# A change to a kernel

A Trainium2 kernel in raw Bass. Each change is traced through the code before it is run; then its result is given, and at the end why.

## The inputs

From the reference program:

~~~python
D_MODEL = 1024
BATCH = 1
SEQ = 512
DEPTH = 2
N_META = 16
POOL_WIDTH = D_MODEL // 2
POOL_WINDOWS = (2, 4, 8, 16)
POOL_GROUPS = len(POOL_WINDOWS)
POOL_GROUP_DIM = POOL_WIDTH // POOL_GROUPS
N_HEADS = 8
QK_NOPE_DIM = 64
QK_ROPE_DIM = 32
QK_HEAD_DIM = QK_NOPE_DIM + QK_ROPE_DIM
V_HEAD_DIM = 64
MLA_WIDTH = N_HEADS * V_HEAD_DIM
KV_LORA_RANK = 256
Q_LORA_RANK = 768
ROPE_THETA = 10000.0
NORM_EPS = 1e-6
Q_BLOCK = 128
MASK_VALUE = -1e30
IN_SPLITS = (POOL_WIDTH, POOL_WIDTH, Q_LORA_RANK, KV_LORA_RANK, QK_ROPE_DIM, MLA_WIDTH, D_MODEL, D_MODEL)
D_IN = sum(IN_SPLITS)
IN_SPLIT_POINTS = tuple(int(v) for v in np.cumsum(IN_SPLITS)[:-1])
DEPTH_2 = 1
N_ATTN_HEADS = 8
SUB_HEAD_DIM = 64
V_HEAD_DIM_2 = 2 * SUB_HEAD_DIM
ATTN_WIDTH = N_ATTN_HEADS * V_HEAD_DIM_2
LAMBDA_BASE = 0.8
LAMBDA_AMP = 0.6
LAMBDA_RATE = 0.3
LRU_WIDTH = 1024
LRU_BLOCKS = 8
LRU_BLOCK_DIM = LRU_WIDTH // LRU_BLOCKS
CONV_WIDTH = 4
CONV_PAD_LEFT = (CONV_WIDTH - 1) // 2
LRU_C = 8.0
def setup_inputs(seed=0):
    out = dict(first_inputs(seed))
    for name, value in second_inputs(seed + 1).items():
        if name != "x":
            out[name + "_2"] = value
    return out
def setup_inputs(seed=0):
    import zlib
    import numpy as np
    out = dict(_drawn_inputs(seed))
    spreads = {}
    factors = {'norm_gain': 3.384,
     'pool_scale': 7.432,
     'q_a_norm_gain': 8.0,
     'kv_a_norm_gain': 8.0,
     'q_norm_gain': 8.0,
     'k_norm_gain': 8.0,
     'b_gates_2': 47.126,
     'q_norm_gain_2': 24.272,
     'k_norm_gain_2': 12.934,
     'attn_subln_gain_2': 109.695,
     'lru_ba_2': 200.0,
     'lru_bi_2': 200.0,
     'norm2_gain_2': 9.779,
     'b_group_router_2': 34.634,
     'b_expert_router_2': 44.8,
     'norm1_gain_2': 3.254,
     'lambda_q1_2': 6.163,
     'lambda_k1_2': 5.797,
     'lambda_k2_2': 5.626,
     'conv_w_2': 27.728,
     'conv_b_2': 64.0,
     'lru_wa_2': 45.512,
     'lru_wi_2': 43.408,
     'lru_lambda_2': 41.824,
     'w_lru_o_2': 8.0}
    for name, (base, spread) in spreads.items():
        noise = np.random.default_rng([zlib.crc32(name.encode()), seed]).standard_normal(out[name].shape)
        drawn = base * np.exp(spread * noise) if base else spread * noise
        out[name] = __import__('jax').numpy.asarray(drawn.astype(out[name].dtype))
    for name, factor in factors.items():
        out[name] = (out[name] * factor).astype(out[name].dtype)
    return out
~~~

## The kernel

This version passes the check below. Parts that the changes do not touch are left out, as marked.

~~~python
import math
from contextlib import ExitStack
import numpy as np
import concourse.bass as bass
from concourse import mybir
from concourse.alu_op_type import AluOpType as ALU
F32 = mybir.dt.float32
I32 = mybir.dt.int32
F32R = mybir.dt.float32r
U32 = mybir.dt.uint32
ACT = mybir.ActivationFunctionType
AX = mybir.AxisListType
P = 128
D = 1024
DC = D // P
SEQ = 512
META = 16
T = META + SEQ
HALF = T // 2
LAYERS = 2
HEADS = 8
NOPE, ROPE, VD = 64, 32, 64
QK = NOPE + ROPE
QR, KVR = 768, 256
QC, KC = QR // P, KVR // P
POOLW = 512
PG = POOLW // P
# ... lines 28 to 39 left out
ACCS = 4
K_IDENT, K_MASK, K_ROT2, K_ROT1, K_FREQ, K_META, K_CNT = 0, 128, 256, 384, 416, 417, 433
K_BD = K_CNT + PG * PAD
# ... lines 43 to 53 left out
S = SEQ
QT = S // P
# ... lines 56 to 66 left out
def constants():
# ... lines 68 to 74 left out
    for m in range(ROPE):
        k = m + 16 if m < 16 else m - 16
        t[NOPE + k, K_ROT1 + m] = -1.0 if m < 16 else 1.0
    freq = (10000.0 ** (-(np.arange(16, dtype=np.float32) / np.float32(16)).astype(np.float64))).astype(np.float32)
    t[NOPE:QK, K_FREQ] = np.tile(freq, 2)
    t[:, K_META:K_META + META] = np.arange(META)
    for g in range(PG):
# ... lines 82 to 100 left out
class Counts:
    def __init__(self, known=None):
        self.known = known
# ... lines 104 to 106 left out
    def mark(self, sem, label=None, by=1):
        self.value[sem.name] = self.value.get(sem.name, 0) + by
        if label is not None:
            assert (sem.name, label) not in self.marks, label
            self.marks[sem.name, label] = (self.inside and self.inside[0], self.value[sem.name])
    def enter(self, loop, index, trips):
        self.inside = (loop, index)
        self.trips[loop] = trips
        self.begun = dict(self.value)
    def leave(self):
        loop = self.inside[0]
        for name, v in self.value.items():
            start = self.begun.get(name, 0)
            if v > start:
                self.start[loop, name], self.per[loop, name] = start, v - start
                self.value[name] = start + (v - start) * self.trips[loop]
        self.inside = None
    def _value(self, name, loop, v, back):
        if loop is None:
            return v
        per = self.known.per[loop, name]
        if self.inside and self.inside[0] == loop:
            return self.inside[1] * per + (v - back * per)
        return v + (self.known.trips[loop] - 1) * per
    def at(self, sem, label, back=0):
        if self.known is None:
            return 1
        loop, v = self.known.marks[sem.name, label]
        return self._value(sem.name, loop, v, back)
    def in_pass(self, sem, label, index):
        if self.known is None:
            return 1
        loop, v = self.known.marks[sem.name, label]
        return index * self.known.per[loop, sem.name] + v
    def now(self, sem):
# ... lines 142 to 148 stand in the diff
        def sb(name, shape, dt=F32):
            return ctx.enter_context(nc.sbuf_tensor(name, shape, dt))
        def sb_split(name, shape):
            with nc.sbuf_tensor(name + "_split", shape, F32R) as split:
                pass
            return sb(name, shape), split
        def sem(name):
            return ctx.enter_context(nc.semaphore(name))
        ring, ring_split = sb_split("ring", [P, SLOTS, SLOT_F])
        hres = sb("hres", [P, DC, T])
        h = sb("h", [P, DC, T])
        upad, upad_split = sb_split("upad", [P, PG, PAD + T])
        zp, zp_split = sb_split("zp", [P, PG, T])
        latent = sb("latent", [P, QC + KC, T])
        krope = sb("krope", [P, 2, T])
        qk, qk_split = sb_split("qk", [P, 2 * HEADS, T])
        v, v_split = sb_split("v", [P, NT, HEADS * VD])
        work, work_split = sb_split("work", [P, DC, T])
        gate = sb("gate", [P, 2, T])
        o = sb("o", [P, PG, T])
        trig = sb("trig", [P, 2, T])
        const = sb("const", [P, K_END])
        ones = sb("ones", [P, P])
        vecs = sb("vecs", [P, LAYERS * LV])
        lv = sb("lv", [P, LV])
        small = sb("small", [P, 16])
        vec2 = sb("vec2", [P, V_END])
        half_bias = sb("half_bias", [P, V_LM - V_BG])
        lamt = sb("lamt", [P, 4 * SUB])
# ... lines 178 to 188 left out
        qT, kT = qk[:, 0:HEADS, :], qk[:, HEADS:, :]
# ... lines 190 to 194 left out
        cosT, sinT = trig[NOPE:QK, 0, :], trig[NOPE:QK, 1, :]
# ... lines 196 to 204 left out
        m_up = [zp_split[:, c, :] if c < PG else upad_split[:, c - PG, PAD:] for c in range(DC)]
# ... lines 206 to 209 left out
        rot1 = const[NOPE:QK, K_ROT1:K_ROT1 + ROPE]
        xr = hres[:, :, META:T]
# ... lines 212 to 217 left out
        gelu = [zp[:, c, 0:S] if c < PG else o[:, c - PG, 0:S] for c in range(DC)]
        tmp = [v[:, i, :] for i in range(NT)]
        probs2 = [[gate[:, c, 0:S] for c in range(2)], [krope[:, c, 0:S] for c in range(2)],
# ... lines 221 to 234 left out
        R = o[:, :, :].rearrange("p c t -> p (c t)")
# ... lines 236 to 240 left out
        dve_evacuated = sem("dve_evacuated")
        act_made = sem("act_made")
        dve_made = sem("dve_made")
        pool_made = sem("pool_made")
# ... lines 245 to 251 left out
        stored = sem("stored")
# ... lines 253 to 264 left out
        held = sem("held")
        def rows(w, c0, c1):
            return w[:, c0:c1].rearrange("(k p) n -> p k n", p=P)
        def layer_granules(layer):
            w = a["w_in"][layer]
            return [
                ("cq0", rows(w, C_Q, C_Q + 512)), ("cq1", rows(w, C_Q + 512, C_Q + 1024)),
                ("u", rows(w, C_U, C_U + 512)),
                ("kvb", rows(a["w_kv_b"][layer], 0, HEADS * (NOPE + VD))),
# ... lines 274 to 288 left out
        START = {"rope": KC * HEADS * (NOPE + VD)}
# ... lines 290 to 303 left out
        background = ([("z", i) for i in range(PG)] + [("pg", i) for i in range(PG)]
                      + [x for m in range(DC) for x in (("gp", m), ("yp", m))])
        items = [(hd, i) for hd in range(HEADS) for i in range(NT)]
# ... lines 307 to 310 left out
        def gate_uses():
# ... lines 312 to 315 left out
            order += [("zm", c) for c in range(PG)] + [("gm", m) for m in range(DC)]
# ... lines 317 to 321 left out
        items2 = [(hd, i) for hd in range(HEADS) for i in range(QT)]
# ... lines 323 to 329 left out
        JOBS_A = ([(("c", j), f"cq{j // 4}", j % 4) for j in range(2, QC + KC)]
                  + [(("u", j), "u", j) for j in range(PG)])
        JOBS_C = ([(("zm", j), "zm", j) for j in range(2, PG)] + [(("gm", m), f"gm{m // 4}", m % 4) for m in range(DC)]
# ... lines 333 to 339 left out
        def _(sp):
            sp.dma_start(const[:, :], a["const"]).then_inc(const_loaded, 16)
            sp.dma_start(krope[NOPE:QK, 0, META:T].bitcast(I32),
                         a["positions"].to_broadcast([ROPE, SEQ])).then_inc(const_loaded, 16)
            sp.wait_ge(pool_made, at(pool_made, "vrows"))
            for l in range(LAYERS):
                r = LV * l
                for name, r0, k, m in (("norm_gain", 0, DC, P), ("q_a_norm_gain", 8, QC, P),
                                       ("kv_a_norm_gain", 14, KC, P), ("pool_scale", 16, PG, P),
                                       ("q_norm_gain", 20, 1, QK), ("k_norm_gain", 21, 1, QK)):
                    sp.dma_start(vrows[r + r0:r + r0 + k, 0:m],
                                 a[name][l].rearrange("(k m) -> k m", k=k)).then_inc(vec_loaded, 16)
                    mark(vec_loaded, None, 16)
            for name, r0, k in (("norm1_gain_2", V_N1, DC), ("norm2_gain_2", V_N2, DC), ("b_gates_2", V_BG, 16),
# ... lines 354 to 359 left out
                sp.dma_start(vrows2[r0:r0 + k, :], src).then_inc(vec_loaded, 16)
                mark(vec_loaded, None, 16)
            for name, r0 in (("q_norm_gain_2", V_QN), ("k_norm_gain_2", V_KN)):
                for sub in range(2):
                    sp.dma_start(vrows2[r0:r0 + 1, SUB * sub:SUB * sub + SUB], a[name]).then_inc(vec_loaded, 16)
                    mark(vec_loaded, None, 16)
            for i, name in enumerate(("lambda_q1_2", "lambda_k1_2", "lambda_q2_2", "lambda_k2_2")):
                sp.dma_start(lamt[:, i * SUB:(i + 1) * SUB], a[name].to_broadcast([P, SUB])).then_inc(vec_loaded, 16)
                mark(vec_loaded, None, 16)
            with nc.allow_non_contiguous_dma(reason="narrow router weights"):
                sp.dma_start(router[:, :, 0:GROUPS], a["w_group_router_2"][0].rearrange("(k p) n -> p k n", p=P))\
                    .then_inc(vec_loaded, 16)
                sp.dma_start(router[:, :, GROUPS:], a["w_expert_router_2"][0].rearrange("(k p) n -> p k n", p=P))\
                    .then_inc(vec_loaded, 16)
            sp.dma_start(router_bias[:, 0:GROUPS], a["b_group_router_2"].to_broadcast([P, GROUPS]))\
                .then_inc(vec_loaded, 16)
            sp.dma_start(router_bias[:, GROUPS:], a["b_expert_router_2"].to_broadcast([P, EXPERTS]))\
                .then_inc(vec_loaded, 16)
            mark(vec_loaded, "vectors", 64)
            with sp.Fori(0, LAYERS) as layer:
                n.enter("layer", layer, LAYERS)
                for i, (name, src) in enumerate(layer_granules(layer)):
                    slot = PLACE1[i]
                    before = [x for x, place in zip(LAST1[:i], PLACE1) if place == slot]
                    last = before[-1] if before else [x for x, place in zip(LAST1, PLACE1) if place == slot][-1]
                    sp.wait_ge(w_free[slot], at(w_free[slot], ("used", last), back=not before))
                    sp.sem_inc(held, 1)
                    sp.dma_start(weight(name), src).then_inc(w_loaded[slot], 16)
                    if name == "kvb":
                        sp.dma_start(weight("rope"), rows(a["w_in"][layer], C_ROPE, C_ROPE + ROPE))\
# ... lines 390 to 398 left out
            for name in GRANULES2:
                slot = shapes1[name][0]
                last, in_slot[slot] = in_slot[slot], name
                sp.wait_ge(w_free[slot], at(w_free[slot], ("used", last)))
                if name == "lru":
                    for kind, x in enumerate(("lru_wa_2", "lru_wi_2")):
                        for d in range(DIRS):
                            at_ = 16 * kind + 8 * d
                            sp.dma_start(weight(name)[:, at_:at_ + 8, :],
                                         a[x][0, d].rearrange("b d e -> d b e")).then_inc(w_loaded[slot], 16)
                    mark(w_loaded[slot], name, 64)
                else:
                    sp.dma_start(weight(name), w2[name]).then_inc(w_loaded[slot], 16)
                    mark(w_loaded[slot], name, 16)
                if name == "q0":
                    sp.wait_ge(dve_made, at(dve_made, ("qr", HEADS - 1)))
                    sp.dma_start(trig[:, :, 0:S], a["rotary"]).then_inc(const_loaded, 16)
                    mark(const_loaded, "rotary", 48)
            for i in range(QT):
                sp.wait_ge(act_evacuated, at(act_evacuated, ("h_tok", i)))
                sp.dma_start(h_rows[i * P:(i + 1) * P, :], h_tok[:, i, :]).then_inc(h_stored, 16)
            def expert_weights(expert, over, kinds=("gate", "up", "down")):
                for x in kinds:
                    name = x + over
                    slot = shapes1[name][0]
                    sp.wait_ge(w_free[slot], at(w_free[slot], ("used", name), back=1) if over else
                               expert + at(w_free[slot], ("used", in_slot[slot])))
                    sp.sem_inc(held, 1)
                    sp.dma_start(weight(name), a[f"w_expert_{x}_2"][0, expert].rearrange("(k p) n -> p k n", p=P))\
                        .then_inc(w_loaded[slot], 16)
                    mark(w_loaded[slot], (name, "alone") if isinstance(expert, int) else name, 16)
            expert_weights(0, "", ("gate", "up"))
            with sp.Fori(0, EXPERTS - 1) as e:
                n.enter("expert weights", e, EXPERTS - 1)
                expert_weights(e + 1, "", ("gate", "up"))
                expert_weights(e, "", ("down",))
                n.leave()
            expert_weights(EXPERTS - 1, "", ("down",))
            sp.wait_ge(dve_made, at(dve_made, "over"))
            tiles = sp.value_load(over_i[0:1, 0:1], min_val=0, max_val=OVER)
            with sp.If(tiles > 0):
                with sp.Fori(0, tiles) as k:
                    n.enter("over", k, 1)
                    expert_weights(sp.value_load(over_i[0:1, bass.ds(k + 1, 1)], min_val=0, max_val=EXPERTS - 1), "+")
                    n.leave()
            for i in range(QT):
# ... lines 445 to 454 stand in the diff
            def accumulator(label, reader):
                slot = len(jobs) % ACCS
                if len(jobs) >= ACCS:
                    before, by = jobs[-ACCS]
                    pe.wait_ge(by, at(by, before))
                    pe.sem_inc(held, 1)
                jobs.append((label, reader))
                n.slots[label] = slot
                return acc[:, slot, :, :]
            def done(ins, label):
                ins.then_inc(psum_filled, 1)
                mark(psum_filled, label)
            def drained():
                last = {by.name: (before, by) for before, by in jobs[-ACCS:]}
                for before, by in last.values():
                    pe.wait_ge(by, at(by, before))
                jobs.clear()
            def loaded(name):
                slot = shapes1[name][0]
                pe.wait_ge(w_loaded[slot], at(w_loaded[slot], name))
            def used(ins, name):
                slot = shapes1[name][0]
                ins.then_inc(w_free[slot], 1)
                mark(w_free[slot], ("used", name))
            def free(name):
                slot = shapes1[name][0]
                pe.drain().then_inc(w_free[slot], 1)
                mark(w_free[slot], ("used", name))
            def product(label, reader, lhs, rhs, rows_=P, at_row=0, before=None):
                dst = accumulator(label, reader)
                for k, w in enumerate(lhs):
                    if before:
                        before(k)
# ... lines 488 to 493 left out
            def product_split(label, reader, name, j, up, low, before=None):
                dst = accumulator(label, reader)
                pe.wait_ge(dve_made, at(dve_made, ("wlow",) + label))
                pe.sem_inc(held, 1)
                w1, w0 = w_up[job_no[label] % 2], columns(name, j, ring_split)
                for k in range(DC):
                    if before:
                        before(k)
# ... lines 502 to 508 left out
            for slot in range(SLOTS):
                pe.sem_inc(w_free[slot], LAYERS * 3)
# ... lines 511 to 520 left out
            pe.wait_ge(pool_made, at(pool_made, "vrows"))
# ... lines 522 to 527 left out
            pe.wait_ge(pool_made, at(pool_made, "ones"))
            with pe.Fori(0, LAYERS) as layer:
                n.enter("layer", layer, LAYERS)
                chunk = lambda x: (lambda k: x[:, k, :])
                product("ss_h", act_evacuated, [ones[:, :]] * DC, chunk(latent),
                        before=lambda k: pe.wait_ge(squared, at(squared, ("sq", k), back=1)))
# ... lines 534 to 537 left out
                for name, c0, kinds in (("cq0", 0, 4), ("cq1", 4, 4)):
                    loaded(name)
                    for j in range(kinds):
                        c = c0 + j
                        if c < 2:
                            product(("c", c), act_evacuated,
                                    [weight(name)[:, k, j * P:(j + 1) * P] for k in range(DC)], chunk(h),
                                    before=h_ready if c == 0 else None)
                        else:
                            product_split(("c", c), act_evacuated, name, j, h_up, h_low,
                                          before=h_split if c == 2 else None)
                    free(name)
                loaded("u")
                for j in range(PG):
# ... lines 552 to 558 left out
                product("rope", dve_evacuated, [weight("rope")[:, k, :] for k in range(DC)], chunk(h),
                        rows_=ROPE, at_row=NOPE)
                pe.wait_ge(dve_evacuated, at(dve_evacuated, "rope"))
                product("rotk", dve_evacuated, [rot1], lambda k: krope[NOPE:QK, 0, :],
                        rows_=ROPE, at_row=NOPE)
                wkv = weight("kvb").rearrange("p k (h c) -> p k h c", h=HEADS)
                pe.wait_ge(dve_made, at(dve_made, ("cn", QC + KC - 1)))
                for i, (t0, nt) in enumerate(TILES):
                    dst = accumulator(("v", i), act_evacuated)
                    for k in range(KC):
                        ins = nc.tensor.matmul(dst[0:nt, 0, :], ckv[:, k, t0:t0 + nt], wkv[:, k, :, NOPE:],
                                               start=(k == 0), stop=(k == KC - 1))
                    done(ins, ("v", i))
                def k_head(hd):
                    product(("k", hd), act_evacuated, [wkv[:, k, hd, 0:NOPE] for k in range(KC)],
                            chunk(ckv), rows_=NOPE)
# ... lines 575 to 589 left out
                def rotq(hd):
                    pe.wait_ge(dve_made, at(dve_made, ("qn", hd)))
                    product(("rotq", hd), dve_evacuated, [rot1], lambda k: qT[NOPE:QK, hd, :],
                            rows_=ROPE, at_row=NOPE)
                for hd in range(HEADS + 2):
                    if hd < HEADS:
# ... lines 596 to 598 left out
                        if hd == HEADS - 1:
# ... lines 600 to 603 left out
                    if 1 <= hd <= HEADS:
                        kss(hd - 1)
                        qss(hd - 1)
                    if 2 <= hd < HEADS:
                        rotq(hd - 2)
                def scores(s):
# ... lines 610 to 614 left out
                    for c0 in range(0, t0 + nt, 512):
                        c1 = min(c0 + 512, t0 + nt)
                        ins = nc.tensor.matmul(dst[0:nt, c0:c1], qT[0:QK, hd, t0:t0 + nt],
                                               kT[0:QK, hd, c0:c1], start=True, stop=True)
# ... lines 619 to 641 left out
                def back(x):
                    kind, m = x
                    if kind == "z":
# ... lines 645 to 648 left out
                        if m == PG - 1:
                            free("z")
                    elif kind == "pg":
                        if m == 0:
                            loaded("pg")
                        pe.wait_ge(dve_made, at(dve_made, ("mixed", m)))
                        product(x, dve_evacuated, [weight("pg")[:, m, :]], lambda k: upad[:, m, PAD:])
                        if m == PG - 1:
# ... lines 657 to 665 left out
                    else:
                        if m == 0:
                            loaded("pup")
                            pe.wait_ge(dve_evacuated, at(dve_evacuated, ("pg", PG - 1)))
                        product(x, dve_evacuated, [weight("pup")[:, k, m * P:(m + 1) * P] for k in range(PG)],
# ... lines 671 to 674 left out
                for s in range(STEPS):
# ... lines 676 to 679 left out
                    if s < 2:
                        rotq(HEADS - 2 + s)
# ... lines 682 to 686 left out
                for c in range(PG):
# ... lines 688 to 690 left out
                    else:
                        product_split(("zm", c), dve_evacuated, "zm", c, h_up, h_low,
                                      before=(lambda k: pe.wait_ge(dve_made, at(dve_made, ("hlow2", k))))
# ... lines 694 to 696 left out
                for m in range(DC):
# ... lines 698 to 703 left out
                    if m == 0:
                        pe.wait_ge(dve_made, at(dve_made, ("og", PG - 1)))
                    product(("ym", m), dve_evacuated,
                            [weight("mup")[:, k, m * P:(m + 1) * P] for k in range(PG)], chunk(o))
                free("mup")
                free("gm1")
                for m in range(DC):
# ... lines 711 to 713 left out
                    product_split(("out", m), dve_evacuated, g, m % 4, m_up, m_low,
                                  before=(lambda k: pe.wait_ge(dve_made, at(dve_made, ("mlow", k))))
# ... lines 716 to 720 left out
            def product2(label, reader, lhs, rhs, before=None):
                dst = accumulator(label, reader)
                for k, w in enumerate(lhs):
                    if before:
                        before(k)
                    ins = nc.tensor.matmul(dst[:, 0, :], w, rhs(k), start=(k == 0), stop=(k == len(lhs) - 1))
                done(ins, label)
            def projection(label, reader, name, j, rhs, before=None):
                if j == 0:
                    loaded(name)
                product2(label, reader, [weight(name)[:, k, j * P:(j + 1) * P] for k in range(DC)], rhs, before)
# ... lines 732 to 734 left out
            product2("ss_1", act_evacuated, [ones[:, :]] * DC, lambda k: latent[:, k, META:T],
                     before=lambda k: pe.wait_ge(squared, at(squared, ("sq", k))))
# ... lines 737 to 742 left out
            for c in range(2 * DC + 2):
                if c < 2 * DC:
                    name = ("q0", "q1", "k0", "k1")[c // 4]
                    projection(("qk", c), act_evacuated, name, c % 4, on_h2,
                               before=(lambda k: pe.wait_ge(dve_made, at(dve_made, ("h1", k)))) if c == 0 else None)
# ... lines 748 to 801 left out
            def lru(u):
                d, c = lru_units[u]
                if d == 0:
                    pe.wait_ge(pool_made, at(pool_made, ("conv", c)))
# ... lines 806 to 811 left out
            for m in range(DC):
# ... lines 813 to 818 left out
                projection(("ya", m), dve_evacuated, f"ao{m // 4}", m % 4, lambda k: q2[:, k, :],
                           before=(lambda k: pe.wait_ge(dve_made, at(dve_made, ("on", k)))) if m == 0 else None)
# ... lines 821 to 823 left out
            for m in range(DC):
                projection(("gl", m), act_evacuated, f"gl{m // 4}", m % 4, on_h2)
                projection(("yl", m), dve_evacuated, f"lo{m // 4}", m % 4, lambda k: gelu[k],
                           before=(lambda k: pe.wait_ge(dve_made, at(dve_made, ("lru_y", k)))) if m == 0 else None)
            for m in range(DC):
                projection(("out2", m), dve_evacuated, f"xo{m // 4}", m % 4, lambda k: merged[:, k, :],
                           before=(lambda k: pe.wait_ge(dve_made, at(dve_made, ("mg2", k)))) if m == 0 else None)
            product2("ss_2", act_evacuated, [ones[:, :]] * DC, lambda k: merged[:, k, :],
                     before=lambda k: pe.wait_ge(act_made, at(act_made, ("sq2", k))))
# ... lines 833 to 881 left out
            def weights_of(name, expert):
                slot = shapes1[name][0]
                pe.wait_ge(w_loaded[slot], at(w_loaded[slot], name) if expert is None else
# ... lines 885 to 937 left out
            with pe.If(tiles > 0):
                with pe.Fori(0, tiles) as k:
                    n.enter("over", k, 1)
                    pe.wait_ge(dve_made, at(dve_made, ("pick", "+")))
                    pe.sem_inc(held, 1)
# ... lines 943 to 957 left out
        def _(act):
            def result(label):
                act.wait_ge(psum_filled, at(psum_filled, label))
                slot = known.slots[label] if known else 0
# ... lines 962 to 968 left out
            nc.scalar.activation(sinT, krope[NOPE:QK, 0, :], ACT.Sin).then_inc(act_made, 1)
            mark(act_made)
            nc.scalar.activation(cosT, krope[NOPE:QK, 1, :], ACT.Sin, scale=-1.0,
                                 bias=small[NOPE:QK, 0:1]).then_inc(act_made, 1)
            mark(act_made, "trig")
            def squares(c, of, label):
                act.wait_ge(dve_evacuated, at(dve_evacuated, of))
                nc.scalar.activation(latent[:, c, :], hres[:, c, :], ACT.Square).then_inc(squared, 1)
# ... lines 977 to 980 left out
            def weights_upper(jobs_, i):
                if i < len(jobs_):
# ... lines 983 to 985 left out
                    if i >= 2:
                        act.wait_ge(psum_filled, at(psum_filled, jobs_[i - 2][0]))
                        act.sem_inc(held, 1)
# ... lines 989 to 991 left out
            with act.Fori(0, LAYERS) as layer:
# ... lines 993 to 1018 left out
                for i in range(2):
                    ins = nc.scalar.activation(flat2(work[NOPE:QK, 2 + i, :]), src[NOPE:QK], ACT.Square)
                ins.then_inc(act_made, 1)
                mark(act_made, "sq_rope")
                for i, (t0, nt) in enumerate(TILES):
                    result(("v", i))
                    slot = known.slots["v", i] if known else 0
# ... lines 1026 to 1040 left out
                for hd in range(HEADS + 1):
                    if hd < HEADS:
                        if hd == 0:
                            act.wait_ge(pool_made, at(pool_made, ("krep", 0)))
                        head("k", hd, NOPE, kT[0:NOPE, hd, :], work[0:NOPE, 2 + hd % 2, :])
# ... lines 1046 to 1067 left out
                for s in range(STEPS):
                    if s < len(items):
# ... lines 1070 to 1072 left out
                        slot = known.slots["s", s] if known else 0
# ... lines 1074 to 1084 left out
                    if 2 <= s < len(items) + 2:
# ... lines 1086 to 1088 left out
                        slot = known.slots["t", s - 2] if known else 0
# ... lines 1090 to 1097 left out
                    if s >= 3:
# ... lines 1099 to 1101 left out
                        slot = known.slots["o", s - 3] if known else 0
# ... lines 1103 to 1110 left out
                for c in range(PG):
# ... lines 1112 to 1132 left out
            def result2(label):
                act.wait_ge(psum_filled, at(psum_filled, label))
                return acc[:, known.slots[label] if known else 0, 0, :]
# ... lines 1136 to 1165 left out
            for s in range(STEPS2):
                if s < len(items2):
# ... lines 1168 to 1171 left out
                    slot = known.slots["s2", s] if known else 0
# ... lines 1173 to 1197 left out
            for c in range(DC + LAG):
                if c < DC:
                    evacuated(nc.scalar.activation(gelu[c], result2(("lg", c)), ACT.Copy), ("lg", c))
                if c >= LAG:
                    i = c - LAG
                    if i >= 2:
                        act.wait_ge(dve_made, at(dve_made, ("on", i - 2)))
                    elif i == 0:
                        act.wait_ge(pool_made, at(pool_made, ("conv", DC - 1)))
                    root2(("oss", i), tmp[2 + i % 2], P)
                    if i + 2 < DC:
                        output_squares(i + 2)
            act.wait_ge(act_evacuated, at(act_evacuated, ("lg", DC - 1)))
            for c in range(DC):
                made(nc.scalar.activation(gelu[c], gelu[c], ACT.Gelu_apprx_tanh), ("gelu", c))
            def lru_gates(u):
                d, c = lru_units[u]
                act.wait_ge(psum_filled, at(psum_filled, ("lru", u)))
                slot = known.slots["lru", u] if known else 0
                if u:
                    act.wait_ge(dve_made, at(dve_made, ("lru_in", u - 1)))
                else:
                    act.wait_ge(dve_made, at(dve_made, ("on", DC - 1)))
                b = V_BA - V_BG + 8 * d + c
                nc.scalar.activation(tmp[0], acc[:, slot, 0, :], ACT.Tanh, scale=0.5, bias=half_bias[:, b:b + 1])
                b += V_BI - V_BA
                evacuated(nc.scalar.activation(tmp[1], acc[:, slot, 1, :], ACT.Tanh, scale=0.5,
                                               bias=half_bias[:, b:b + 1]), ("lru", u))
                act.wait_ge(dve_made, at(dve_made, ("lru_z", u)))
                if u >= 4:
                    act.wait_ge(dve_made, at(dve_made, ("scan", u - 4)))
                made(nc.scalar.activation(unit_tiles(u)[0], tmp[2], ACT.Exp, scale=-1.0), ("lru_a", u))
# ... lines 1230 to 1238 stand in the diff
                elif label[0] == "gl":
                    j = i - DC
                    if j < 2:
                        act.wait_ge(dve_evacuated, at(dve_evacuated, ("ya", DC - 2 + j)))
                    else:
                        act.wait_ge(dve_made, at(dve_made, ("mg2", j - 2)))
                evacuated(nc.scalar.activation(gate[:, i % 2, 0:S], src, ACT.Tanh, scale=0.5,
                                               bias=half_bias[:, col:col + 1]), label)
            for m in range(DC):
                if m:
                    lru_gates(2 * m)
                    lru_gates(2 * m + 1)
                gate2(("ga", m), m, m)
                if m == 0:
                    lru_gates(0)
                    lru_gates(1)
                if m % 2 == 1:
                    for u in range(4 * (m // 2), 4 * (m // 2) + 4):
                        act.wait_ge(dve_made, at(dve_made, ("lru_f", u)))
                        made(nc.scalar.activation(unit_tiles(u)[2], unit_tiles(u)[2], ACT.Sqrt, scale=0.5),
                             ("lru_m", u))
            for m in range(DC):
                gate2(("gl", m), DC + m, DC + m)
            act.wait_ge(dve_evacuated, at(dve_evacuated, ("out2", DC - 1)))
            for c in range(DC):
                made(nc.scalar.activation(merged[:, c, :], xr[:, c, :], ACT.Square), ("sq2", c))
            root2("ss_2", tmp[2], D)
            def both(label):
                act.wait_ge(psum_filled, at(psum_filled, label))
                return acc[:, known.slots[label] if known else 0, :, :].rearrange("p a b -> p (a b)")
# ... lines 1269 to 1283 left out
            def results(over, row):
# ... lines 1285 to 1290 left out
                act.sem_inc(held, 1)
                act.dma_start(y_rows[bass.ds(row, P), :], y_out).then_inc(y_stored, 16)
                mark(y_stored, ("y", over), 16)
            act.sem_inc(y_stored, 1)
# ... lines 1295 to 1297 left out
            act.sem_inc(turned_x, 1)
# ... lines 1299 to 1301 left out
            act.sem_inc(turned_x, 1)
            with act.Fori(0, EXPERTS - 1) as e:
# ... lines 1304 to 1307 left out
                act.sem_inc(turned_x, 1)
# ... lines 1309 to 1322 left out
            act.sem_inc(all_stored, 1)
        @block.vector
        def _(dve):
            def result(label):
                dve.wait_ge(psum_filled, at(psum_filled, label))
                slot = known.slots[label] if known else 0
# ... lines 1329 to 1346 left out
            ang, turns = trig[NOPE:QK, 0, :], trig[NOPE:QK, 1, :]
            nc.vector.tensor_copy(ang[:, 0:META], const[NOPE:QK, K_META:K_META + META])
            chain(nc.vector.tensor_copy(ang[:, META:T], krope[NOPE:QK, 0, META:T].bitcast(I32)))
            chain(ts(ang[:, META:T], ang[:, META:T], float(META), None, ALU.add))
            chain(ts(ang, ang, const[NOPE:QK, K_FREQ:K_FREQ + 1], None, ALU.mult))
# ... lines 1352 to 1361 left out
            chain(ts(krope[NOPE:QK, 0, :], ang, 3.1415925, -3.1415925, ALU.min, ALU.max))
            dve.wait_ge(dve_step, now(dve_step))
            made(stt(out=krope[NOPE:QK, 1, :], in0=krope[NOPE:QK, 0, :], scalar=-1.0,
                     in1=krope[NOPE:QK, 0, :], op0=ALU.mult, op1=ALU.max), "angles")
            for c in range(DC):
                result(("x", c))
                slot = known.slots["x", c] if known else 0
                nc.vector.tensor_copy(hres[:, c, 0:META], acc[:, slot, 1, 0:META])
                evacuated(nc.vector.tensor_copy(hres[:, c, META:T], acc[:, slot, 0, :]), ("x", c))
            result("vecs")
            slot = known.slots["vecs"] if known else 0
            evacuated(nc.vector.tensor_copy(vecs[:, :], acc[:, slot, 0, 0:LAYERS * LV]), "vecs")
            result("vec2")
            slot = known.slots["vec2"] if known else 0
# ... lines 1376 to 1379 left out
            with dve.Fori(0, LAYERS) as layer:
# ... lines 1381 to 1383 left out
                chain(nc.vector.memset(small[NOPE:QK, 8:9], 1.0))
# ... lines 1385 to 1388 left out
                for c in range(DC):
                    made(stt(out=h[:, c, :], in0=hres[:, c, :], scalar=lv[:, c:c + 1], in1=work[:, 0, :],
# ... lines 1391 to 1397 left out
                        lower(columns(name, j, ring_split), columns(name, j), w_up[i % 2],
                              ("wlow",) + label, ("wup",) + label)
                for c in range(DC):
                    if c == 0:
                        dve.wait_ge(dve_made, at(dve_made, ("h", DC - 1)))
                    lower(h_low[c], h[:, c, :], h_up[c], ("hlow", c), ("hup", c))
                for i in range(DC):
                    weights_lower(JOBS_A, i)
                def pool_in(g):
                    evacuated(nc.vector.tensor_copy(flat2(upad[:, g, PAD:]), result(("u", g))), ("u", g))
                pool_in(0)
                weights_lower(JOBS_A, DC)
                for label, tile, c0, c1 in (("ss_cq", 0, 0, QC), ("ss_ckv", 1, QC, QC + KC)):
                    inverse(label, tile)
                    for c in range(c0, c1):
                        made(stt(out=latent[:, c, :], in0=latent[:, c, :], scalar=lv[:, 8 + c:9 + c],
                                 in1=work[:, tile, :], op0=ALU.mult, op1=ALU.mult), ("cn", c))
                    pool_in(1 + tile)
                    if tile == 0:
                        weights_lower(JOBS_A, DC + 1)
                pool_in(3)
                src = result("rope")
                dve.wait_ge(act_made, at(act_made, "sq_rope"))
                dve.wait_ge(act_made, at(act_made, "trig"))
                evacuated(ts(flat2(krope[NOPE:QK, 0, :]), src[NOPE:QK], lv[NOPE:QK, 21:22], None, ALU.mult), "rope")
                src = result("rotk")
                evacuated(nc.vector.tensor_tensor(flat2(krope[NOPE:QK, 1, :]), src[NOPE:QK], flat2(sinT), ALU.mult),
                          "rotk")
                chain(nc.vector.tensor_tensor(krope[NOPE:QK, 0, :], krope[NOPE:QK, 0, :], cosT, ALU.mult))
# ... lines 1427 to 1433 stand in the diff
                    first = const[:, K_CNT + g * PAD:K_CNT + (g + 1) * PAD]
                    chain(nc.vector.tensor_tensor(win_[:, PAD:2 * PAD], win_[:, PAD:2 * PAD], first, ALU.mult))
                    nc.vector.tensor_tensor(upad[:, g, PAD:2 * PAD], win_[:, PAD:2 * PAD],
                                            upad[:, g, PAD:2 * PAD], ALU.subtract)
                    made(stt(out=upad[:, g, 2 * PAD:], in0=win_[:, 2 * PAD:], scalar=1.0 / w,
                             in1=upad[:, g, 2 * PAD:], op0=ALU.mult, op1=ALU.subtract), ("mixed", g))
                def k_norm(hd):
                    inverse(("kss", hd), 0, QK)
                    dve.wait_ge(pool_made, at(pool_made, ("krep", hd)))
                    made(stt(out=kT[0:QK, hd, :], in0=kT[0:QK, hd, :], scalar=small[0:QK, 8:9],
                             in1=work[0:QK, 0, :], op0=ALU.mult, op1=ALU.mult), ("kn", hd))
                def q_norm(hd):
                    inverse(("qss", hd), 1, QK)
                    made(stt(out=qT[0:QK, hd, :], in0=qT[0:QK, hd, :], scalar=lv[0:QK, 20:21],
                             in1=work[0:QK, 1, :], op0=ALU.mult, op1=ALU.mult), ("qn", hd))
                def q_rope(hd):
                    src = result(("rotq", hd))
                    turned = work[NOPE:QK, 6, :]
                    if hd:
                        dve.wait_ge(dve_made, at(dve_made, ("qr", hd - 1)))
                    evacuated(nc.vector.tensor_tensor(flat2(turned), src[NOPE:QK], flat2(sinT), ALU.mult),
                              ("rotq", hd))
                    chain(nc.vector.tensor_tensor(qT[NOPE:QK, hd, :], qT[NOPE:QK, hd, :], cosT, ALU.mult))
                    dve.wait_ge(dve_evacuated, at(dve_evacuated, ("rotq", hd)))
                    made(nc.vector.tensor_tensor(qT[NOPE:QK, hd, :], qT[NOPE:QK, hd, :], turned, ALU.add),
                         ("qr", hd))
                for hd in range(HEADS + 1):
                    if hd < HEADS:
                        k_norm(hd)
# ... lines 1463 to 1468 stand in the diff
                    if kind == "z":
                        dve.wait_ge(act_made, at(act_made, ("tanh",) + x))
                        evacuated(stt(out=flat2(zp[:, m, :]), in0=flat2(gate[:, gate_no[x] % 2, :]), scalar=1.0,
                                      in1=src, op0=ALU.add, op1=ALU.mult), x)
                    elif kind == "pg":
                        dve.wait_ge(dve_evacuated, at(dve_evacuated, ("z", m)))
                        evacuated(stt(out=flat2(zp[:, m, :]), in0=src, scalar=lv[:, 16 + m:17 + m],
                                      in1=flat2(zp[:, m, :]), op0=ALU.mult, op1=ALU.mult), x)
                    elif kind == "yp":
                        dve.wait_ge(act_evacuated, at(act_evacuated, ("gp", m)))
                        if m == 0:
                            dve.wait_ge(dve_made, at(dve_made, ("qr", HEADS - 1)))
                        g = gate[:, gate_no["gp", m] % 2, :]
                        evacuated(stt(out=flat2(work[:, m, :]), in0=flat2(g), scalar=1.0, in1=src,
                                      op0=ALU.add, op1=ALU.mult), x)
                def normalise(s):
                    hd, i = items[s]
                    t0, nt = TILES[i]
                    r = small[0:nt, 5 + s % 3:6 + s % 3]
                    dve.wait_ge(act_evacuated, at(act_evacuated, ("s", s)))
                    chain(nc.vector.reciprocal(r, r))
                    made(ts(probs[s % 3][0:nt, 0:t0 + nt], probs[s % 3][0:nt, 0:t0 + nt], r, None, ALU.mult),
                         ("p", s))
                for s in range(STEPS):
                    if s < len(items):
                        hd, i = items[s]
                        t0, nt = TILES[i]
                        result(("s", s))
                        slot = known.slots["s", s] if known else 0
# ... lines 1498 to 1507 left out
                    if s < 2:
                        q_rope(HEADS - 2 + s)
# ... lines 1510 to 1513 left out
                for c in range(PG):
# ... lines 1515 to 1539 left out
                for m in range(DC):
                    weights_lower(JOBS_C, m + 12)
                    src = result(("out", m))
                    evacuated(stt(out=flat2(hres[:, m, :]), in0=src, scalar=0.25, in1=flat2(hres[:, m, :]),
# ... lines 1544 to 1546 left out
            def result2(label):
                dve.wait_ge(psum_filled, at(psum_filled, label))
                return acc[:, known.slots[label] if known else 0, 0, :]
# ... lines 1550 to 1594 left out
            for s in range(STEPS2):
                if s < len(items2):
                    dve.wait_ge(psum_filled, at(psum_filled, ("s2", s)))
                    slot = known.slots["s2", s] if known else 0
# ... lines 1599 to 1619 left out
            for c in range(DC):
                if c >= 2:
                    dve.wait_ge(pool_made, at(pool_made, ("conv", c - 2)))
# ... lines 1623 to 1683 left out
            for m in range(DC):
                weighed(("yl", m), ("gl", m), m, gate[:, m % 2, 0:S])
                dve.wait_ge(dve_evacuated, at(dve_evacuated, ("yl", m)))
                made(tt(merged[:, m, :], merged[:, m, :], gate[:, m % 2, 0:S], ALU.add), ("mg2", m))
            for m in range(DC):
                evacuated(stt(out=xr[:, m, :], in0=result2(("out2", m)), scalar=0.5, in1=xr[:, m, :],
                              op0=ALU.mult, op1=ALU.add), ("out2", m))
# ... lines 1691 to 1738 left out
            dve.wait_ge(psum_filled, at(psum_filled, ("out2", 0)))
# ... lines 1740 to 1814 left out
                    chain(ts(mine, mine, over_t[:, bass.ds(k, 1)], None, ALU.subtract))
                    made(pick(picks[0], mine.unsqueeze(2)), ("pick", "+"))
                    dve.wait_ge(psum_filled, at(psum_filled, ("pick", "+")))
                    made(nc.vector.tensor_copy(rows_of[:, 0:1], acc[:, 3, 1, 0:1]), ("rows_of", "+"))
                    hidden("+")
                    hidden_turned("+")
                    n.leave()
            for i in range(QT):
                dve.wait_ge(rows_back[i], 32)
                for j in range(2):
                    ins = stt(out=x_tok[:, i, :], in0=returned[:, 2 * i + j, :],
                              scalar=R[:, R_WT + 4 * j + i:R_WT + 4 * j + i + 1], in1=x_tok[:, i, :],
                              op0=ALU.mult, op1=ALU.add)
                    if j == 0:
                        ins.then_inc(summed, 1)
                        dve.wait_ge(summed, i + 1)
                ins.then_inc(combined, 1)
        @block.gpsimd
        def _(pool):
            nc.gpsimd.memset(vrows2, 0.0).then_inc(pool_step, 1)
            mark(pool_step)
            nc.gpsimd.memset(vrows, 0.0).then_inc(pool_made, 1)
            mark(pool_made, "vrows")
            nc.gpsimd.memset(ones[:, :], 1.0).then_inc(pool_made, 1)
            mark(pool_made, "ones")
            def chain(ins):
                ins.then_inc(pool_step, 1)
                mark(pool_step)
# ... lines 1843 to 1848 stand in the diff
                        pool.wait_ge(dve_made, at(dve_made, ("mixed", g - 1)))
                    src = upad[:, g, :]
                    bufs = [winA, winB] if g % 2 == 0 else [winB, winA]
                    lo = 0
                    order = [bufs[(g - j) % 2] for j in range(g + 1)]
                    for j, dst in enumerate(order):
                        sh = 2 ** j
                        lo += sh
                        if g == 1 and j == 0:
                            pool.wait_ge(dve_made, at(dve_made, ("mixed", 0)))
                        ins = nc.gpsimd.tensor_tensor(dst[:, lo:], src[:, lo:], src[:, lo - sh:PAD + T - sh], ALU.add)
                        src = dst
                        if j < g:
# ... lines 1862 to 1872 stand in the diff
                nc.gpsimd.tensor_copy(lru_x[:, c, 0:S], tmp[2 + c % 2]).then_inc(pool_made, 1)
                mark(pool_made, ("conv", c))
            def gather(label, column):
                nc.gpsimd.indirect_dma_start(x_gath, None, h_rows,
                                             bass.IndirectOffsetOnAxis(column, 0)).then_inc(x_gathered, 16)
                mark(x_gathered, label, 16)
            pool.wait_ge(dve_made, at(dve_made, ("lru_y", DC - 1)))
            chain(nc.gpsimd.memset(padf[:, 0:D], 0.0))
            for k in range(OVER):
                pool.dma_start(y_rows[(EXPERTS + k) * P:(EXPERTS + k + 1) * P, :], padf[:, 0:D])\
                    .then_inc(y_zeroed, 16)
            pool.wait_ge(h_stored, 16 * QT)
            pool.wait_ge(dve_made, at(dve_made, "rows_of"))
            gather("x0", rows_of[:, 0:1])
            with pool.Fori(0, EXPERTS) as e:
                n.enter("gathers", e, EXPERTS)
                pool.wait_ge(turned_x, e + 1)
                pool.sem_inc(held, 1)
                nc.gpsimd.tensor_copy(column[:, :], rows_of[:, bass.ds(e + 1, 1)]).then_inc(pool_step, 1)
                mark(pool_step)
                pool.wait_ge(pool_step, now(pool_step))
                pool.sem_inc(held, 1)
                gather(("x", ""), column[:, :])
                n.leave()
            pool.wait_ge(dve_made, at(dve_made, "over"))
            tiles = pool.value_load(over_i[0:1, 0:1], min_val=0, max_val=OVER)
            with pool.If(tiles > 0):
                with pool.Fori(0, tiles) as k:
                    n.enter("over", k, 1)
                    pool.wait_ge(dve_made, at(dve_made, ("rows_of", "+")))
                    pool.sem_inc(held, 1)
# ... lines 1904 to 1920 left out
def build(nc, shapes, known):
# ... lines 1922 to 1924 left out
    return program(nc, a, out, known)
def kernel(**inputs):
# ... lines 1927 to 1932 left out
    known = build(_bacc.Bacc("TRN2", target_bir_lowering=False, num_devices=1), shapes, None)
    nc = _bacc.Bacc("TRN2", target_bir_lowering=False, num_devices=1)
    build(nc, shapes, known)
    result = _run(nc, [{"in_" + name: x for name, x in arrays.items()}], core_ids=[0])
    return result.results[0]["out"]
~~~

## The check

Each version is built for the chip and then run in the instruction-level simulator with its race detector on. The run must end, and the outputs must be finite and agree with the reference within bounds. A version can fail by a data race, a semaphore race, a deadlock, NaN or inf, wrong values, a read of memory that it has not written, or a refusal by the build. The simulator fills memory that was never written with NaN and refuses most reads of bytes that still belong to an earlier tile.

## Change 1, to the kernel above

~~~diff
--- before.py
+++ after.py
@@ -142,7 +142,7 @@
         if self.known is None:
             return 1
         return self._value(sem.name, self.inside and self.inside[0], self.value[sem.name], 0)
-def program(nc, a, out, known=None, debug=None):
+def program(nc, a, out, known=None):
     n = Counts(known)
     mark, at, now, in_pass = n.mark, n.at, n.now, n.in_pass
     with ExitStack() as ctx:
@@ -445,10 +445,6 @@
                 sp.wait_ge(combined, i + 1)
                 sp.dma_start(out[0, i * P:(i + 1) * P, :], x_tok[:, i, :]).then_inc(stored, 16)
             sp.wait_ge(stored, 16 * QT)
-            if debug is not None:
-                sp.wait_ge(dve_evacuated, at(dve_evacuated, ("out2", DC - 1)))
-                sp.dma_start(debug, hres[:, :, :]).then_inc(stored, 16)
-                sp.wait_ge(stored, 16 * QT + 16)
         @block.tensor
         def _(pe):
             jobs = []
@@ -1230,9 +1226,7 @@
                 made(nc.scalar.activation(tmp[3], tmp[2], ACT.Tanh), ("lru_t", u))
             def gate2(label, col, i):
                 src = result2(label)
-                if i >= 2:
-                    before = ("mg2" if label[0] == "gl" or i >= 2 and False else "x", 0)
-                if i == 1 or i == 0:
+                if i < 2:
                     act.wait_ge(psum_filled, at(psum_filled, ("t2", len(items2) - 1)))
                 if label[0] == "ga" and i >= 2:
                     act.wait_ge(dve_evacuated, at(dve_evacuated, ("ya", i - 2)))
@@ -1427,7 +1421,7 @@
                 dve.wait_ge(dve_evacuated, at(dve_evacuated, "rotk"))
                 made(nc.vector.tensor_tensor(krope[NOPE:QK, 0, :], krope[NOPE:QK, 0, :], krope[NOPE:QK, 1, :],
                                              ALU.add), "kR")
-                for g in range(PG):
+                def mix(g):
                     w = 2 ** (g + 1)
                     dve.wait_ge(pool_made, at(pool_made, ("window", g)))
                     win_ = winA if g % 2 == 0 else winB
@@ -1463,6 +1457,8 @@
                         q_norm(hd)
                     if 1 <= hd < HEADS - 1:
                         q_rope(hd - 1)
+                    if 1 <= hd <= PG:
+                        mix(hd - 1)
                 def back(x):
                     kind, m = x
                     src = result(x) if kind != "gp" else None
@@ -1843,6 +1839,11 @@
                 pool.wait_ge(pool_step, now(pool_step))
             with pool.Fori(0, LAYERS) as layer:
                 n.enter("layer", layer, LAYERS)
+                pool.wait_ge(dve_made, at(dve_made, "kR"))
+                pool.sem_inc(held, 1)
+                for hd in range(HEADS):
+                    nc.gpsimd.tensor_copy(kT[NOPE:QK, hd, :], krope[NOPE:QK, 0, :]).then_inc(pool_made, 1)
+                    mark(pool_made, ("krep", hd))
                 for g in range(PG):
                     pool.wait_ge(dve_evacuated, at(dve_evacuated, ("u", g)))
                     if g >= 2:
@@ -1862,11 +1863,6 @@
                             chain(ins)
                     ins.then_inc(pool_made, 1)
                     mark(pool_made, ("window", g))
-                pool.wait_ge(dve_made, at(dve_made, ("mixed", PG - 1)))
-                pool.sem_inc(held, 1)
-                for hd in range(HEADS):
-                    nc.gpsimd.tensor_copy(kT[NOPE:QK, hd, :], krope[NOPE:QK, 0, :]).then_inc(pool_made, 1)
-                    mark(pool_made, ("krep", hd))
                 n.leave()
             for c in range(DC):
                 pool.wait_ge(dve_made, at(dve_made, ("conv", c)))
~~~

### Trace

1. The hunks, in order.
- `program` loses `debug=None`.
- The SP debug block goes: a wait on `dve_evacuated`, a DMA of `hres`, a wait on `stored`.
- `gate2` loses the local `before`; `i == 1 or i == 0` becomes `i < 2`.
- The DVE loop `for g in range(PG)` becomes `def mix(g)`: `winA`/`winB`, `upad`, `const`, marks `("mixed", g)`.
- `mix(hd - 1)` is called in the head loop for hd 1 to 4.
- The Pool copies into `kT[NOPE:QK, hd, :]` (marks `("krep", hd)`) move to the top of the layer loop, behind `"kR"`.
- The old copies go, and with them `pool.wait_ge(dve_made, at(dve_made, ("mixed", PG - 1)))`.

2. Hunks 1 to 3. `build` calls `program(nc, a, out, known)`, so `debug` was None and the block emitted nothing. `before` was never read in `gate2`. `i` is m or DC + m, from 0 to 15, so `i < 2` selects 0 and 1 as before. The instruction streams are unchanged by these three.

3. Semaphore values. `at` looks up labels recorded in the first build, so reordered marks get new values. Per layer `pool_made` now counts krep 0 to 7 as 3 to 10 (after `vrows` = 1, `ones` = 2) and windows 0 to 3 as 11 to 14; layer 1 adds 12. The number of increments per layer is the same as before on `pool_made`, `dve_made` and `held`. Each of these first two semaphores has one producing engine.

4. Does the new order close a cycle of waits? Pool: wait `"kR"`, krep 0 to 7, then for g: wait `("u", g)`, wait `("mixed", g - 1)` for g ≥ 2 (and `("mixed", 0)` for g = 1), window g. DVE: `pool_in(0..3)`, `"rope"`, `"rotk"`, `"kR"`, then the head loop.
- `"kR"` needs only PE `rope`/`rotk` and ACT `sq_rope`/`trig`; all four `("u", g)` precede it on DVE.
- hd = 0: `k_norm(0)` waits `("krep", 0)`, which needs only `"kR"`.
- hd = 1: `mix(0)` waits window 0, which needs krep 7 issued and `("u", 0)`. Both are available.
- hd = 2: `mix(1)` waits window 1, which needs `("mixed", 0)` from hd = 1.
- hd = 4: `mix(3)` waits window 3, which needs `("mixed", 2)` from hd = 3.
- PE waits `("mixed", m)` only in `back`, inside the `STEPS` loop after the head loop, and DVE makes all four before its own `STEPS` loop.
ACT waits `("krep", 0)` at hd = 0, now met earlier. Every wait points to an earlier event, so the printed lines form no cycle.

5. Read of `krope` by the moved copies. `krope[NOPE:QK, 0, :]` is finished by the add marked `"kR"`, and Pool waits on exactly that mark with this layer's index. Both operands are SBUF fp32 starting at partition 64, legal for GpSimd. The next DVE write of `krope` is `"rope"` of layer 1, after `k_norm(7)` of layer 0 waited on `("krep", 7)`. That wait closes the overwrite.

6. Write of `kT[NOPE:QK, hd, :]`, now earlier. Are earlier readers of those bytes finished? Layer 0 `scores` read `kT` on PE; layer 1 `"kR"` follows `result("rotk")`, a later `psum_filled` value from a later matmul. The Trainium skill, page "PSUM — Partial Sum Buffer", states that matmuls start and complete in program order, so those reads are done. `qk_split` aliases `qk`; if `h_up`, `h_low` or `w_up` live there (lines left out), their phase-A readers on PE are the `c` and `u` products, which precede `rope` and `rotk` on PE. The old copies had, beyond `"kR"`, only the window and mix work in front of them, which brings in no further PE or ACT result.

7. Where do `winA` and `winB` live? Their definition is left out. The old order matters here: all windows and mixes finished before krep 0, and ACT's `act.wait_ge(pool_made, at(pool_made, ("krep", 0)))` stood in front of its writes to `kT[0:NOPE, hd, :]` and `work[0:NOPE, 2 + hd % 2, :]`. That wait used to imply `("mixed", 3)`; it no longer does. The question is whether the windows share bytes with `qk` or `work`. A window has PAD + T columns, wider than one T-wide row, so it is a flattened view or its own tensor. If it lay in `kT`, `qT` or `work` rows 0 to 3 or 6, the windows would now overlap head-loop traffic with nothing between them. The printed lines show no such alias, and they do not exclude it.

8. The ACT wait has a printed purpose without any alias. The `("krep", 0)` wait still implies `"kR"`, hence `"sq_rope"` and all of phase A. ACT writes partitions 0 to 63 of `kT`, Pool writes 64 to 95: disjoint. `k_norm(hd)` reads all 96 after `inverse(("kss", hd))` and its own `("krep", hd)` wait.

9. The removed wait on `("mixed", 3)` also separated layer 0's last DVE read of `winB` from layer 1's Pool writes. In layer 1 Pool first waits for `"kR"`, a later `dve_made` value than layer 0's `("mixed", 3)`, from the in-order DVE queue. Reuse across layers is covered by the new wait. After the loop Pool waits `("conv", c)`, also later on `dve_made`.

10. Windows within a layer. g = 0: bufs [A, B], order [A]. g = 1: bufs [B, A], order [A, B]; the write to A waits `("mixed", 0)`. g = 2: order [A, B, A], waits `("mixed", 1)`, which follows mix(0) as well. g = 3: bufs [B, A], order [A, B, A, B], waits `("mixed", 2)`. The finals A, B, A, B match `win_`. These lines are untouched, and the mixes still run in order 0 to 3.

11. Neighbours of `mix` on DVE. It follows `q_norm`/`q_rope`, which touch `qT` and `work`; it touches `win_`, `upad` and `const`. `upad[:, g]` was written by `pool_in(g)`; `mix(g)` waits window g, and Pool waited `("u", g)` before that, so the write is ordered. Inside, `chain` guards the scaled `win_` columns, and the two `upad` writes cover disjoint columns. PE reads `upad[:, m, PAD:]` after `("mixed", m)`. `w` and `win_` become locals; `k_norm`, `q_norm`, `q_rope` and `back` as printed use neither, and `back` sets its own `g`. Arithmetic is unchanged.

12. Weighing. No cycle, no changed count and no unordered access appears in the printed lines. The riskiest new access is the early Pool write of `kT[NOPE:QK, hd, :]`, closed by `pool.wait_ge(dve_made, at(dve_made, "kR"))`. The open risk is step 7: windows now run beside the head loop, and an alias of `winA`/`winB` in the left-out lines would give a data race. On what is printed, the version is expected to pass.

Verdict before the run: it passes the check (chance of passing: 66 in 100).

### Result

The version failed with a data race.

~~~text
RaceCondition: Serialization hazard (Pool instruction with Q7 core 0 reading SBUF partitions 64-79 then Pool instruction with Q7 core 4 reading SBUF partitions 64-79): the earlier instruction is Pool instruction #15 and engine Pool is only synchronized with Pool instructions through #7 when the current instruction issues; two Q7 cores both reading, or both writing, the same 16 SBUF partitions at the same time can corrupt data and hang the Pool engine (seen on trn2 hardware). Make the Pool engine wait for the earlier instruction's completion before it issues the current one.
Earlier instruction:
I-11854 :  PL TensorCopy out=[dt.float32@qk_set+548592:[[8448, 32], [1, 528]]] in=[dt.float32@krope_set+67584:[[1056, 32], [1, 528]]]  update:S[pool_made]++1
Current instruction:
I-11860 :  PL TensorTensor wait:S[dve_evacuated]>=R[Pool_tmp_11857] out=[dt.float32@zp_set+1:[[2112, 128], [1, 543]]] in=[dt.float32@upad_set+1:[[2176, 128], [1, 543]], dt.float32@upad_set:[[2176, 128], [1, 543]]] op=AluOpType.add  update:S[pool_made]++1
~~~

## Trying a fix

The message names two Pool instructions. The earlier, Pool #15, is the TensorCopy of `krope[NOPE:QK, 0, :]` into `kT[NOPE:QK, hd, :]`; the current one is window 0's first TensorTensor, from `upad` into a view of `zp`. The copy covers 32 partitions from 64, so its Q7 core 0 reads 64-79; the window covers 128 from 0, so its core 4 reads them. Eight copies after #7 make #15 `("krep", 7)`. The moved copies set it off: window 0 follows them and waits only for `("u", 0)`, which precedes `"kR"` and proves no copy finished. Formerly `("mixed", PG - 1)` stood between windows and copies. The repair must wait for the last copy's completion once, before the `g` loop. Layer 1's copies are already behind layer 0's windows: its `"kR"` follows `mix(3)`, which waited for window 3.

~~~diff
--- before.py
+++ after.py
@@ -1845,4 +1845,5 @@
                     nc.gpsimd.tensor_copy(kT[NOPE:QK, hd, :], krope[NOPE:QK, 0, :]).then_inc(pool_made, 1)
                     mark(pool_made, ("krep", hd))
+                pool.wait_ge(pool_made, at(pool_made, ("krep", HEADS - 1)))
                 for g in range(PG):
                     pool.wait_ge(dve_evacuated, at(dve_evacuated, ("u", g)))
~~~

The wait counts all eight krep increments of this layer, 10 in layer 0 and 22 in layer 1, before any window issues. Pool alone raises `pool_made`, and the window increments come after the wait, so no count moves and none races. The copies need only `"kR"`, so no cycle forms. The remaining risk is a fault hidden behind this one: windows beside the head loop could share bytes through left-out definitions, though window 0 writes `zp`, which the printed head loop, apart from `mix`, leaves alone. Chance of passing: 80 in 100.

The patched version passed the check.

The run confirms that one wait on `("krep", HEADS - 1)` orders the copies before the windows in both layers; the patched version was not run on a chip. It cures the fault, since the wait is on completion, and keeps the early copies and the interleaved mixes. It gives up the overlap of the copies with window 0.

## Why change 1 failed

The deciding rule comes from the message: two Q7 cores must not both read, or both write, the same 16 partitions at once, even in different tensors. It can corrupt data and hang the Pool engine, as seen on trn2. The Trainium skill, page "GPSIMD Engine Reference", says consecutive Pool instructions are no barrier between cores. Before the change, the next layer's window 0 waited for a `("u", 0)` that DVE issued after `k_norm(7)`.

The trace in hindsight. No step examined the moved copies' neighbours on Pool. Step 11 did this only for `mix` on DVE. Step 4 wrote that window 0 "needs krep 7 issued", and step 12 then claimed that no "unordered access appears in the printed lines", taking Pool issue order as completion order. The diff shows no wait on `pool_made` or `pool_step` between the last copy and the first `nc.gpsimd.tensor_tensor`. Step 7 noted that the old order finished all windows before krep 0, and step 9 treated the removed `("mixed", 3)` wait as a cross-layer guard. Neither asked what now separates the copies from the windows on Pool itself. Step 7's alias was not the reported fault: the message puts window 0's output in `zp_set`, and the patched version passes with the mixes still inside the head loop.

To carry over. The Q7 cores are counted from the operand's start partition. When a move puts two GpSimd instructions next to each other whose operands overlap in partitions but start at different ones, so that different cores read, or write, the same 16 partitions, check that the second waits for the first one's completion, directly or through another engine, even if they touch different tensors and share only reads. A wait on another engine's mark orders them only if that mark itself follows the first one's completion.
